# A change to a kernel

A Trainium2 kernel in raw Bass. Each change is traced through the code before it is run; then its result is given, and at the end why.

## The inputs

From the reference program:

~~~python
D_MODEL = 1024
BATCH = 1
SEQ = 512
DEPTH = 4
N_MIXERS = 3
SB_HEAD_DIM = 128
SB_HEADS = D_MODEL // SB_HEAD_DIM
DIFF_HALF_DIM = 128
DIFF_HEADS = D_MODEL // (2 * DIFF_HALF_DIM)
MEM_HEAD_DIM = 64
MEM_HEADS = 4
MEM_LEN = 256
MEM_WIDTH = MEM_HEADS * MEM_HEAD_DIM
MIX_WIDTH = D_MODEL
IN_WIDTH = 3 * MIX_WIDTH + MEM_WIDTH
OUT_IN_WIDTH = MIX_WIDTH + MEM_WIDTH
CONV_WIDTH = 3
D_FF = -(-8 * D_MODEL // (3 * 256)) * 256
BLOCK_Q = 128
N_DIFF = (DEPTH + 1) // 3
N_CONV = DEPTH // 3
NORM_EPS = 1e-6
HEAD_NORM_EPS = 1e-5
LAMBDA_STD = 0.1
DEPTH_2 = 1
D_A = D_MODEL
SGU_CHUNK = 128
SGU_GROUPS = 8
RWKV_HEAD = 64
D_B = D_MODEL
N_HEADS_B = D_B // RWKV_HEAD
LORA_W = _lora_dim(1.8, 0.5)
LORA_A = _lora_dim(1.8, 0.5)
LORA_G = _lora_dim(0.6, 0.8)
C_B = 3 * D_B + LORA_W + LORA_A + LORA_G
P_TOTAL = 2 * D_A + C_B + 2 * D_MODEL
D_FF_2 = 4 * D_MODEL
LN_EPS = 1e-5
GN_EPS = 64e-5
_first_inputs = second_inputs
_narrow_inputs = second_inputs
def setup_inputs(seed=0):
    out = dict(first_inputs(seed))
    for name, value in second_inputs(seed + 1).items():
        if name != "x":
            out[name + "_2"] = value
    return out
def setup_inputs(seed=0):
    import zlib
    import numpy as np
    out = dict(_drawn_inputs(seed))
    spreads = {}
    factors = {}
    for name, (base, spread) in spreads.items():
        noise = np.random.default_rng([zlib.crc32(name.encode()), seed]).standard_normal(out[name].shape)
        drawn = base * np.exp(spread * noise) if base else spread * noise
        out[name] = __import__('jax').numpy.asarray(drawn.astype(out[name].dtype))
    for name, factor in factors.items():
        out[name] = (out[name] * factor).astype(out[name].dtype)
    return out
~~~

## The kernel

This version passes the check below. Parts that the changes do not touch are left out, as marked.

~~~python
import math
from contextlib import ExitStack
import numpy as np
import concourse.bass as bass
from concourse import mybir
F32 = mybir.dt.float32
F32R = mybir.dt.float32r
ALU = mybir.AluOpType
ACT = mybir.ActivationFunctionType
AX = mybir.AxisListType
S_ = 512
D = 1024
KT = D // 128
# ... lines 14 to 27 left out
K_END = 2565
# ... lines 29 to 52 left out
class Tally:
    def __init__(self, handle):
        self.handle, self.n, self.value, self.counted = handle, 0, {}, False
    def up(self, *keys, by=1):
        self.n += by
        for k in keys:
            self.value[k] = self.n
        return self.handle, by
    def at(self, key):
        return self.handle, self.value[key] if self.counted else 0
    def now(self):
        return self.handle, self.n
class Nothing:
    def then_inc(self, sem, by):
        return self
class Engine:
    def __init__(self, e):
        self.e, self.passed, self.table = e, {}, None
    def wait_ge(self, sem, value):
        if self.e is not None and self.passed.get(id(sem), 0) < value:
            self.passed[id(sem)] = value
            self.e.wait_ge(sem, value)
    def mm(self, out, l, r, start, stop, skip=False):
        return self.e.matmul(out, l, r, start=start, stop=stop, skip_group_check=skip) if self.e else Nothing()
    def tp(self, out, in_, ident):
        return self.e.transpose(out, in_, ident) if self.e else Nothing()
    def act(self, out, in_, func, scale=1.0, bias=0.0, accum=None):
        if not self.e:
            return Nothing()
        table = TABLES.get(func)
        if table and table != self.table:
            self.table = table
            if table == EXPSET:
                self.e.preload_act_table_set(EXPSET)
        if func == ACT.Copy:
            return self.e.activation(out, in_, func, scale=scale)
        return self.e.activation(out, in_, func, bias=bias, scale=scale, accum_out=accum)
    def tt(self, out, a, b, op):
        return self.e.tensor_tensor(out, a, b, op) if self.e else Nothing()
# ... lines 92 to 95 left out
    def stt(self, out, a, s, b, op0, op1):
        return self.e.scalar_tensor_tensor(out=out, in0=a, scalar=s, in1=b, op0=op0, op1=op1) if self.e else Nothing()
    def cp(self, out, in_):
        return self.e.tensor_copy(out, in_) if self.e else Nothing()
# ... lines 100 to 116 left out
    def dma(self, out, in_):
        return self.e.dma_start(out, in_) if self.e else Nothing()
# ... lines 119 to 124 left out
        for k0, kc, src, a0 in parts:
            j = -(-kc // -(-kc // (USZ // width)))
            self.parts += [(k0 + x, min(j, kc - x), src, a0 + x) for x in range(0, kc, j)]
        self.width, self.form, self.ntok, self.norm, self.bank, self.needs, self.gives, self.arg = (
            width, form, ntok, norm, bank, tuple(needs), tuple(gives), arg)
        self.lat, self.later, self.dve = lat, tuple(later), dve
class Step:
    def __init__(self, name, *args, pe=0.0, lat=0.0, far=3.0, act=0.0, dve=0.0, pool=0.0, wait=0.15, gap=0.1, hold=False, needs=(),
                 gives=(), group=None, last=False):
        self.name, self.args, self.pe, self.lat, self.far, self.needs, self.gives = name, args, pe, lat, far, tuple(needs), tuple(gives)
        self.parts, self.wait, self.gap, self.hold = (act, dve, pool), wait, gap, hold
        self.group, self.last = group, last
def job_steps(job, grain=2):
    out = []
    for cg in range(job.c0, job.c0 + job.ncols, job.width):
# ... lines 140 to 143 left out
        for pi, (k0, kc, src, a0) in enumerate(job.parts):
            for mi in range(tiles):
                for ka in range(0, kc, grain):
# ... lines 147 to 149 left out
                    out.append(Step("mm", job, cg, pi, mi, ka, kb, pe=cols * (kb - ka), group=(job.name, cg, pi), last=last,
                                    needs=job.needs if cg == job.c0 and pi == 0 else job.later if pi else (),
                                    lat=job.lat if end else 0.0, act=tiles / 2 * 1.75 if end and job.form == "N" else 1.05 if mi == 0 and ka == 0 and grain > 1 else 0.0,
                                    dve=1.25 if mi == 0 and ka == 0 and not end else job.dve * tiles if end and job.form == "T" else 0.0,
                                    gives=job.gives if end and cg + job.width >= job.c0 + job.ncols else ()))
# ... lines 155 to 161 left out
def arrange(*chains, even=0):
    t, free, given, at, ready, holder, out = 0.0, [0.0] * 3, {}, [0] * len(chains), [0.0] * len(chains), None, []
    left = [sum(s.pe + s.lat for s in c) for c in chains]
    while any(i < len(c) for i, c in zip(at, chains)):
        best = None
        for n, c in enumerate(chains):
# ... lines 168 to 172 left out
            begin = max([t if s.pe else 0.0, ready[n]] + [given[x] for x in s.needs])
# ... lines 174 to 176 left out
        begin, _, n = best
# ... lines 178 to 199 left out
def stick_steps(l, heads, u):
    out = []
    for h in heads:
        out += [Step("stick_scores", l, h, u, pe=2.2, far=0.0, needs=[("qkv", l, h // 2)] + ([("head", l, h - 2)] if h > 1 else []),
                     gives=[("scored", l, h)])]
        for b in range(3):
            out += [Step("stick_log", l, h, u, b, far=0.0, act=(1.9, 1.9, 1.25)[b], gives=[("ln", l, h, b)])]
        for b in range(3):
            out += [Step("stick_plus", l, h, u, b, far=0.0, wait=0.0, dve=(0.7, 0.7, 0.42)[b], pool=(0.3, 0.55, 0.3)[b], needs=[("ln", l, h, b)],
                         gives=[("log", l, h, b)])]
        for b in range(3):
            out += [Step("stick_high", l, h, u, b, far=0.0, wait=0.0, act=(0.6, 0.6, 0.35)[b], needs=[("log", l, h, b)], gives=[("high", l, h, b)])]
        for b in range(3):
            out += [Step("stick_low", l, h, u, b, far=0.0, wait=0.0, dve=(0.69, 0.69, 0.42)[b], needs=[("high", l, h, b)],
                         gives=[("split", l, h, b)])]
        out += [Step("stick_sums", l, h, u, pe=2.6, far=0.0, act=1.4, pool=1.0, needs=[("split", l, h, b) for b in range(3)],
                     gives=[("exp", l, h)]),
                Step("stick_values", l, h, u, pe=2.2, far=0.0, act=0.6, dve=0.69, needs=[("exp", l, h)] + ([("mem", l)] if h >= 4 else []),
                     gives=[("head", l, h)])]
    return out
def diff_steps(l, heads, u):
    out = []
    for h in heads:
        def scores(q):
            w = 0.27 * (q + 1)
            return [Step("diff_scores", l, h, q, 0, u, pe=0.22 * (q + 1), dve=w + 0.4, needs=[("qkv", l, h)] if q == 3 else []),
                    Step("diff_scores", l, h, q, 1, u, pe=0.22 * (q + 1), far=0.0, dve=w + 0.4, gap=0.6 + 0.11 * (q + 1),
                         gives=[("exp", l, h, q)] + ([("scored", l, h)] if q == 0 else []))]
        def turn(q):
            return [Step("diff_probs", l, h, q, u, far=0.0, wait=0.0, dve=0.7 + 0.2 * (q + 1), needs=[("exp", l, h, q)], gives=[("probs", l, h, q)]),
# ... lines 230 to 234 left out
def mem_steps(l):
    out = []
    for n in range(4):
        out += [Step("mem_scores", l, n, pe=0.9, far=0.0, dve=1.6, gap=3.2, gives=[("mem_exp", l, n)], needs=[("mq", l)] if n == 0 else []),
                Step("mem_probs", l, n, far=0.0, wait=0.0, dve=1.8, needs=[("mem_exp", l, n)], gives=[("mem_probs", l, n)]),
# ... lines 240 to 268 left out
def conv_jobs(l):
# ... lines 270 to 272 left out
    for g in range(4):
        jobs.append(Job(("cc", l, g), W, l, D + 256 * g, 256, a, "conv_c", norm=2 * l, arg=g))
        jobs.append(Job(("ch", l, g), W, l, 2 * D + 256 * g, 256, a, "conv_h", norm=2 * l, arg=g))
        jobs.append(Job(("cb", l, g), W, l, 256 * g, 256, a, "conv_b", norm=2 * l, arg=g, needs=[("mem", l)] if g >= 2 else [],
                        gives=[("head", l, 2 * g), ("head", l, 2 * g + 1)]))
# ... lines 278 to 296 left out
def pair_steps(p, u):
# ... lines 298 to 307 left out
    out += [vec("rw_lora", pe=2.6, dve=1.75, wait=1.9), vec("rw_unit", dve=0.5, gap=0.8, gives=[("kk2", p)])]
# ... lines 309 to 326 left out
    for ck in range(8):
        out += [vec("rw_step_a", ck, pe=0.25, dve=0.29, hold=True), vec("rw_step_b", ck, pe=0.6, dve=0.29, wait=-0.25, hold=True,
                                                                        lat=0.0 if ck < 7 else 1.2)]
    out += [vec("rw_out", pe=0.9, dve=0.75, gap=0.8, hold=True), Step("rw_var", p, u, pe=0.9, lat=1.6),
            vec("rw_end", dve=2.3, gives=[("end", p)])]
    return out
def held_jobs():
    W, a = ("w_in_2", 0), [(0, KT, "a", 0)]
    return [Job("held_v", W, "s", D, D, a, "held_v", form="N", norm=9, arg=0),
            Job("held_u", W, "s", 0, D, a, "held", norm=9, arg=8),
            Job("held_b", W, "s", C_GATE + D, D, a, "held", norm=9, arg=16),
            Job("held_a", W, "s", C_GATE, D, a, "held", norm=9, arg=24, gives=[("held",)])]
def mix_jobs(name, Wp, src, needs, later):
    return [Job((name, "mix", mp), (Wp, 0), "s", 256 * mp, 256, [(0, KT, src, 0)], "mix_" + name, norm=9, arg=mp,
                needs=needs, later=later, bank=[6, 7] if mp % 2 == 0 else [0, 1]) for mp in range(4)]
def the_order():
    stages = []
    def stage(ring, *chains, even=0):
        stages.append((ring, arrange(*chains, even=even)))
    order_mem = [Step("load_mem")]
    for l in range(DEPTH):
        W = ("w_mem_kv", l)
# ... lines 349 to 356 stand in the diff
        if KINDS[l] == 2:
            jobs = conv_jobs(l) + out_jobs(l)
            ring, sides = [0, 1, 2, 3], [mem_steps(l)]
        else:
            jobs = qkv_jobs(l) + out_jobs(l)
# ... lines 362 to 364 left out
        both = arrange(*sides, main[:8] + norm + main[8:])
        cut = next(i for i, s in enumerate(both) if s.name == "mm" and s.args[0].name == ("out", l, 1))
# ... lines 367 to 370 left out
        stage([0, 1, 2, 3], main[:8] + [Step("norm", 2 * l + 1, pe=2.5, lat=4.0)] + main[8:])
    stage([0], [Step("norm", 8), Step("first_end")])
# ... lines 373 to 375 left out
    stage([0, 1, 2, 3], lora[:8] + [Step("norm", 9)] + lora[8:])
    pairs = [[s for p in range(u, 8, 2) for s in pair_steps(p, u)] for u in range(2)]
    side = [Step("load_v", needs=[("end", 6)])]
    side += [Step("rw_store", p, far=0.0, dve=0.62, wait=0.7, hold=p == 7, needs=[("end", p)], gives=[("o", p)]) for p in range(8)]
# ... lines 380 to 399 left out
    order, plan, unit, bank = [], [], {}, {}
    for ring, steps in stages:
        turn, later = 0, []
        for s in steps:
# ... lines 404 to 411 left out
            if key not in unit:
# ... lines 413 to 415 left out
                order += [("split_high", unit[key] + AHEAD), ("split_low", unit[key] + AHEAD - 1)]
# ... lines 417 to 425 left out
                later = [("evict", job, cg, tile[2], bank[tile])]
# ... lines 427 to 431 left out
FLAT = [(0, 0, 512), (1, 512, 512), (2, 1024, 256)]
class Semaphores:
    def __init__(self, new):
        self.all = []
        def t(name):
# ... lines 437 to 442 stand in the diff
        self.x_spill, self.x_back, self.sgu_w_in, self.sgu_in = t("x_spill"), t("x_back"), t("sgu_w_in"), t("sgu_in")
        self.out = t("out")
        self.held_out = [t(f"held_out{i}") for i in range(2)]
        self.held_in, self.gate_in = [t(f"held_in{i}") for i in range(2)], [t(f"gate_in{i}") for i in range(4)]
        self.v_in, self.scan_in = [t(f"v_in{q}") for q in range(4)], t("scan_in")
        self.lora_in = [t(f"lora_in{u}") for u in range(2)]
        self.product, self.turned, self.meansq, self.attended = t("product"), t("turned"), t("meansq"), t("attended")
        self.rw_product = [t(f"rw_product{u}") for u in range(2)]
        self.weight_hi, self.norm_hi, self.square, self.rstd = t("weight_hi"), t("norm_hi"), t("square"), t("rstd")
        self.act_evict, self.act_attn, self.act_value, self.act_turn = t("act_evict"), t("act_attn"), t("act_value"), t("act_turn")
        self.rw_act = [t(f"rw_act{u}") for u in range(2)]
        self.weight_lo, self.norm_lo, self.evict, self.operand_lo = t("weight_lo"), t("norm_lo"), t("evict"), t("operand_lo")
        self.dve_attn, self.dve_value = t("dve_attn"), t("dve_value")
        self.rw_dve = [t(f"rw_dve{u}") for u in range(2)]
        self.zeros, self.square_sum, self.gated, self.diagonal = t("zeros"), t("square_sum"), t("gated"), t("diagonal")
# ... lines 458 to 460 left out
class Kernel:
    def __init__(self, d, m, P, sems, order, plan):
        self.d, self.m, self.P, self.S, self.order, self.plan = d, m, P, sems, order, plan
        self.c, self.v, self.st = m["c"], m["v"], m["st"]
        self.ident = m["c"][:, K_IDENT:K_IDENT + 128]
    def bank(self, b):
        return self.P[:, b, :]
    def const(self, k, n=128):
# ... lines 469 to 476 left out
    def operand(self, src):
        m = self.m
        if src in ("a", "mo", "sgu"):
            return m["aH"], m["aL"]
        if src == "mix":
            return m["mixH"], m["mixL"]
        if src == "mem":
            return m["memH"], m["memL"]
# ... lines 485 to 489 left out
def tensor_program(e, K):
    m, P, S, c = K.m, K.P, K.S, K.c
    ident, bank = K.ident, K.bank
    freed = {}
    def take(*banks):
        for b in banks:
            if b in freed:
                tally, key = freed[b]
# ... lines 498 to 519 stand in the diff
                e.wait_ge(*S.x_in[q].at(0))
            b = 4 + k % 2
            take(b)
            for i in range(4):
                t = e.tp(P[:, b, 128 * i:128 * i + 128], m["xn"][:, i, 128 * k:128 * k + 128], ident)
            t.then_inc(*S.turned.up(("x", k)))
            freed[b] = (S.evict, ("x", 0, k))
    def mm(job, cg, pi, mi, ka, kb, u, b):
        hi, lo = K.weights(u)
        k0, kc, src, a0 = job.parts[pi]
        H, L = K.operand(src)
        last_part = pi == len(job.parts) - 1
        if pi == 0 and ka == 0 and (job.form == "T" or mi % 2 == 0):
            take(b)
# ... lines 534 to 537 left out
        for k in range(ka, kb):
            if src == "a":
                e.wait_ge(*S.norm_lo.at((job.norm, k0 + k)))
            elif src == "mem":
                e.wait_ge(*S.norm_lo.at(("mem", k0 + k)))
            elif src == "mix" or src == "mo":
                e.wait_ge(*S.dve_value.at((job.l, k0 + k)))
            else:
                e.wait_ge(*S.operand_lo.at((src, job.l, k0 + k)))
# ... lines 547 to 574 left out
        freed[6] = freed[7] = (S.rstd, (n, "read"))
    def mem_norm():
        accm = m["memT"][:, 0, :]
        e.wait_ge(*S.const_in.at(0))
        e.wait_ge(*S.square_sum.at(("mem", KT - 1)))
        take(6, 7)
        e.mm(P[:, 7, 0:256], K.const(K_MEAN), accm, True, True)
        for q in range(2):
            t = e.mm(P[:, 6, q:q + 1], accm[:, 128 * q:128 * q + 128], K.const(K_MEAN, 1), True, True)
        t.then_inc(*S.meansq.up("mem"))
        freed[6] = freed[7] = (S.rstd, ("mem", "read"))
    def mem_lambda():
        e.wait_ge(*S.evict.at("lambda"))
        take(5)
        e.mm(P[:, 5, 0:2], K.const(K_ONES), K.st[:, 0:2], True, True).then_inc(*S.meansq.up("lambda"))
        freed[5] = (S.rstd, "lambda")
    def mem_scores(l, n):
# ... lines 592 to 595 left out
        for q in range(2):
            tok = 256 * (n % 2) + 128 * q
            for h in range(2):
                rows = slice(64 * h, 64 * h + 64)
                t = e.mm(P[:, 5 + h, 256 * q:256 * q + 256], m["mq"][rows, ht, tok:tok + 128], km[rows, 256 * ht:256 * ht + 256],
                         True, True)
        t.then_inc(*S.attended.up(("mem_scores", l, n)))
        freed[5] = freed[6] = (S.act_attn, ("mem_exp", l, n))
    def mem_turn(l, n):
        e.wait_ge(*S.dve_attn.at(("mem_probs", l, n)))
# ... lines 606 to 661 left out
        freed[B] = (S.dve_value, (l, h))
# ... lines 663 to 676 left out
        freed[b] = (S.act_attn, ("turned", l, h, q))
# ... lines 678 to 695 left out
        freed[b] = (S.act_attn, ("mean_read", l, h))
# ... lines 697 to 750 left out
    def rw_gram(p, u, n):
        A, js = m["rw"][u], ((2, 1), (0, 2))[n]
        src = (A["aa"], A["S2"])[n]
# ... lines 754 to 756 left out
        for ck in range(8):
            for h in range(2):
                rows = slice(64 * h, 64 * h + 64)
# ... lines 760 to 764 left out
    def rw_first(p, u):
        A = m["rw"][u]
        take(3 * u, 3 * u + 1)
        for ck in range(8):
            for h in range(2):
                rows, x = slice(64 * h, 64 * h + 64), ck % 2
# ... lines 771 to 855 left out
    def rw_step_a(p, u, ck):
        A, x, q = m["rw"][u], ck % 2, ck // 2
        rows, cs = slice(64 * x, 64 * x + 64), slice(64 * ck, 64 * ck + 64)
# ... lines 859 to 868 left out
    def rw_step_b(p, u, ck):
        A, x, q = m["rw"][u], ck % 2, ck // 2
        rows = slice(64 * x, 64 * x + 64)
# ... lines 872 to 886 left out
    def rw_out(p, u):
# ... lines 888 to 890 left out
        e.mm(bank(3 * u), K.const(K_BONES), m["rw"][u]["r"], True, True).then_inc(*S.rw_product[u].up((p, "mean")))
        rw_free(u, 0, S.rw_dve[u], (p, "centred"))
    def rw_var(p, u):
        e.wait_ge(*S.rw_act[u].at((p, "squared")))
        take(3 * u)
        e.mm(bank(3 * u), K.const(K_BONES), m["rw"][u]["k"], True, True).then_inc(*S.rw_product[u].up((p, "var")))
        rw_free(u, 0, S.rw_act[u], (p, "var_read"))
    def sgu_turn():
        e.wait_ge(*S.sgu_w_in.at(0))
        for b in range(2):
            take(4 + b)
            for i in range(4):
                t = e.tp(P[:, 4 + b, 128 * i:128 * i + 128], m["wsn"][:, 4 * b + i, :], ident)
            t.then_inc(*S.turned.up(("ws", b)))
            freed[4 + b] = (S.evict, ("ws", b))
    def sgu_mix(g):
# ... lines 907 to 909 left out
        take(b)
# ... lines 911 to 915 left out
        freed[b] = (S.evict, ("sgu_s", g))
    def finish():
        for k in range(KT):
            b = k % 4
            e.wait_ge(*S.evict.at(("y", k)))
            take(b)
            for q in range(4):
# ... lines 923 to 929 stand in the diff
                rw_first=rw_first, rw_level_a=rw_level_a, rw_level_b=rw_level_b, rw_level_c=rw_level_c, rw_init=rw_init,
                rw_solve=rw_solve, rw_start=rw_start, rw_step_a=rw_step_a, rw_step_b=rw_step_b, rw_out=rw_out, rw_var=rw_var, sgu_turn=sgu_turn,
                sgu_mix=sgu_mix, finish=finish, mm=mm)
    for name, *args in K.order:
        if name in todo:
            todo[name](*args)
def scalar_program(e, K):
    m, P, S, c, v, st = K.m, K.P, K.S, K.c, K.v, K.st
    bank = K.bank
    eps = lambda j: c[:, K_EPS + j:K_EPS + j + 1]
    def split_high(u):
        if u >= len(K.plan):
            return
        s, n = u % NSLOT, K.plan[u][2] * K.plan[u][4]
        e.wait_ge(*S.weights_in[s].at(u))
        if u >= NSLOT:
            e.wait_ge(*S.product.at(("unit", u - NSLOT)))
        e.act(m["hi"][s][:, 0:n], m["raw"][s][:, 0:n], ACT.Copy).then_inc(*S.weight_hi.up(u))
    def norm_tile(n, k):
# ... lines 949 to 955 left out
        if k == 0:
            e.act(m["acc"][:, :], x, ACT.Square).then_inc(*S.square.up((n, k)))
        else:
            if k > 2:
                e.wait_ge(*S.square_sum.at((n, k - 2)))
            e.act((m["sq"][:, :], m["scr"][:, 3, :])[k % 2], x, ACT.Square).then_inc(*S.square.up((n, k)))
# ... lines 962 to 997 stand in the diff
        e.act(R, o, ACT.Ln, 1.0, eps(0)).then_inc(*S.rstd.up())
        first = S.rstd.now()
        e.act(rc, oc, ACT.Ln, 1.0, eps(0)).then_inc(*S.rstd.up((key, "read")))
        second = S.rstd.now()
        e.wait_ge(*first)
# ... lines 1003 to 1007 left out
    def mem_norm():
        e.wait_ge(*S.const_in.at(0))
        e.act(m["cR"][:, :], c[:, K_NTRI:K_NTRI + 256], ACT.Copy).then_inc(*S.act_evict.up("signs"))
        rsqrt2("mem", m["memT"][:, 1, :], P[:, 7, 0:256], st[:, 6:8], P[:, 6, 0:2])
    def mem_lambda():
        e.wait_ge(*S.meansq.at("lambda"))
        e.act(st[:, 2:4], P[:, 5, 0:2], ACT.Exp).then_inc(*S.rstd.up("lambda"))
    def evict(job, cg, tile, b):
        o, key, post = bank(b), (job.name, cg, tile), job.post
        mt = (cg - (0 if job.post in ("add", "x") else job.c0)) // 128 + tile
        if post == "memv":
            kv = m["kvs"][:, job.arg % 2, :]
            e.wait_ge(*S.product.at(key))
            e.wait_ge(*S.rstd.at("mem"))
# ... lines 1022 to 1090 left out
    def mem_scores(l, h):
# ... lines 1092 to 1108 left out
    def stick_log(l, h, u, n):
# ... lines 1110 to 1115 left out
        e.wait_ge(*S.act_attn.now())
        e.act(a, a, ACT.Exp, -1.0).then_inc(*S.act_attn.up())
        e.wait_ge(*S.act_attn.now())
# ... lines 1119 to 1237 left out
    def rw_out(p, u):
# ... lines 1239 to 1243 left out
        e.act(A["k"], A["r"], ACT.Square).then_inc(*mine.up((p, "squared")))
    def rw_var(p, u):
# ... lines 1246 to 1248 left out
        e.wait_ge(*mine.now())
# ... lines 1250 to 1275 left out
    def sgu_inverse():
# ... lines 1277 to 1279 left out
        e.wait_ge(*S.act_turn.now())
        e.act(a[:, :, 2], a[:, :, 2], ACT.Exp, -0.5).then_inc(*S.act_turn.up("ln"))
    def finish():
        for k in range(KT):
            e.wait_ge(*S.turned.at(("y", k)))
            e.act(m["y"][:, :, 128 * k:128 * k + 128], bank(k % 4).rearrange("p (q n) -> p q n", q=4), ACT.Copy
                  ).then_inc(*S.act_evict.up(("y", k)))
    todo = dict(load_mem=load_mem, load_x=load_x, norm=norm, mem_norm=mem_norm, mem_lambda=mem_lambda, mem_scores=mem_scores, mem_turn=mem_turn,
# ... lines 1288 to 1292 left out
                sgu_inverse=sgu_inverse, sgu_mix=sgu_mix, finish=finish, split_high=split_high, evict=evict)
    for name, *args in K.order:
        if name in todo:
            todo[name](*args)
def vector_program(e, K):
    m, P, S, c, v, st = K.m, K.P, K.S, K.c, K.v, K.st
    bank = K.bank
    written = {}
    lam0 = 0.8 - 0.6 * math.exp(-0.3)
    def split_low(u):
        if u >= len(K.plan) or u < AHEAD and u < S.weight_lo.n:
            return
        s, n = u % NSLOT, K.plan[u][2] * K.plan[u][4]
        e.wait_ge(*S.weight_hi.at(u))
        e.tt(m["lo"][s][:, 0:n], m["raw"][s][:, 0:n], m["hi"][s][:, 0:n].bitcast(F32), ALU.subtract).then_inc(*S.weight_lo.up(u))
    def norm_low(n, k):
        gc = GAIN[n]
        if gc is not None:
            e.wait_ge(*S.norm_hi.at((n, k)))
# ... lines 1312 to 1328 stand in the diff
            e.cp(m["x"][:, k, :], bank(4 + k % 2)).then_inc(*S.evict.up(("x", 0, k)))
# ... lines 1330 to 1339 stand in the diff
        e.tt(st[:, 4:5], st[:, 3:4], st[:, 2:3], ALU.subtract).then_inc(*S.evict.up())
        e.wait_ge(*S.evict.now())
        e.ts(st[:, 4:5], st[:, 4:5], -lam0, None, ALU.add)
        e.ts(v[:, 108:110], v[:, 108:110], 1.0 - lam0, None, ALU.mult).then_inc(*S.evict.up("lambda set"))
    def evict(job, cg, tile, b):
        o, key, post, R = bank(b), (job.name, cg, tile), job.post, m["R"][:, :]
# ... lines 1346 to 1349 left out
        if post == "memk":
            e.wait_ge(*S.rstd.at("mem"))
            if job.arg >= 2:
                e.wait_ge(*S.kv_out[job.arg - 2].at(0))
            e.tt(m["kvs"][:, job.arg % 2, MEM * mt:MEM * mt + MEM], o[:, 0:MEM], m["memT"][:, 1, :], ALU.mult).then_inc(*S.evict.up(key))
# ... lines 1355 to 1382 left out
        elif post == "conv_h":
# ... lines 1384 to 1388 left out
            e.wait_ge(*S.evict.now())
            e.ts(y, u[:, 2:514], v[:, 80 + ch:81 + ch], None, ALU.mult).then_inc(*S.dve_attn.up())
            e.wait_ge(*S.dve_attn.now())
            e.stt(y, u[:, 1:513], v[:, 72 + ch:73 + ch], y, ALU.mult, ALU.add).then_inc(*S.dve_attn.up())
            e.wait_ge(*S.dve_attn.now())
            e.stt(y, u[:, 0:512], v[:, 64 + ch:65 + ch], y, ALU.mult, ALU.add).then_inc(*S.dve_attn.up(("conv", job.l, ch)))
        elif post == "conv_b":
# ... lines 1396 to 1399 left out
            e.tt(m["mixL"][:, ch, :], y, m["mixH"][:, ch, :].bitcast(F32), ALU.subtract).then_inc(*S.dve_value.up((job.l, ch)))
# ... lines 1401 to 1403 left out
        elif post in ("ffn_up", "ffn2"):
# ... lines 1405 to 1408 left out
            else:
                e.wait_ge(*S.rstd.at(job.norm))
                e.tt(w, o, R, ALU.mult).then_inc(*S.evict.up(key))
                e.wait_ge(*S.evict.now())
                e.stt(y, w, 0.0, w, ALU.max, ALU.mult).then_inc(*S.evict.up(("y",) + key))
            e.wait_ge(*S.act_turn.at(key))
            e.tt(m["bL"][:, f % 16, :], y, m["bH"][:, f % 16, :].bitcast(F32), ALU.subtract).then_inc(*S.operand_lo.up(("b", job.l, f)))
# ... lines 1416 to 1424 left out
        elif post == "shift":
# ... lines 1426 to 1430 left out
            e.wait_ge(*S.evict.now())
            e.ts(A[name], tmp, v[:, 256 + 8 * j + p:257 + 8 * j + p], None, ALU.mult).then_inc(*S.rw_dve[u].up())
            e.wait_ge(*S.rw_dve[u].now())
# ... lines 1434 to 1444 left out
        elif post == "mix_a":
# ... lines 1446 to 1449 left out
            e.wait_ge(*S.evict.now())
# ... lines 1451 to 1459 left out
    def mem_scores(l, h):
# ... lines 1461 to 1465 left out
    def mem_probs(l, h):
# ... lines 1467 to 1599 left out
    def rw_first(p, u):
# ... lines 1601 to 1605 left out
        e.wait_ge(*mine.now())
# ... lines 1607 to 1609 left out
        e.wait_ge(*mine.now())
# ... lines 1611 to 1629 left out
    def rw_solve(p, u):
        A, mine = m["rw"][u], S.rw_dve[u]
        e.wait_ge(*S.rw_product[u].at((p, "WT")))
        for x in range(2):
            e.cp(parity(A["lwd"], x), q8(P[:, 3 * u + 1 + x, 0:256])).then_inc(*mine.up((p, "WT", x)))
        e.memset(A["St"][:, :], 0.0).then_inc(*mine.up((p, "S", 0)))
    def rw_step_a(p, u, ck):
        A, q, rows = m["rw"][u], ck // 2, slice(64 * (ck % 2), 64 * (ck % 2) + 64)
        e.wait_ge(*S.rw_product[u].at((p, "Y", ck)))
        e.tt(A["Y"][rows, :].rearrange("p (h f) -> p h f", h=2), P[rows, 3 * u + 1:3 * u + 3, 256:320],
             A["cs"].rearrange("p (h q f) -> p h q f", h=2, f=64)[rows, ::1 - 2 * (ck % 2), q, :], ALU.add).then_inc(*S.rw_dve[u].up((p, "Y", ck)))
# ... lines 1641 to 1646 left out
    def rw_out(p, u):
        A, mine = m["rw"][u], S.rw_dve[u]
        e.wait_ge(*S.rw_product[u].at((p, "O", 7)))
        e.cp(parity(A["r"], 1), q8(P[:, 3 * u + 2, 0:256])).then_inc(*mine.up((p, "O1")))
        e.wait_ge(*S.rw_product[u].at((p, "mean")))
        e.stt(A["r"], bank(3 * u), -1.0 / 64, A["r"], ALU.mult, ALU.add).then_inc(*mine.up((p, "centred")))
    def rw_end(p, u):
        A, mine = m["rw"][u], S.rw_dve[u]
        e.wait_ge(*S.rw_act[u].at((p, "inv")))
        e.stt(A["r"], A["r"], K.vec(6, p), A["k"], ALU.mult, ALU.mult).then_inc(*mine.up())
        e.wait_ge(*mine.now())
        e.stt(A["r"], A["r"], K.vec(7, p), A["v"], ALU.add, ALU.add).then_inc(*mine.up())
        e.wait_ge(*mine.now())
        e.wait_ge(*S.x_spill.at(0))
        e.tt(m["o"][:, p, :], A["r"], A["g"], ALU.mult).then_inc(*mine.up((p, "o")))
    def rw_store(p):
# ... lines 1663 to 1665 left out
        e.tt(m["bL"][:, p, :], m["o"][:, p, :], m["bH"][:, p, :].bitcast(F32), ALU.subtract).then_inc(*S.operand_lo.up(("rw", "s", p)))
    def sgu_turn():
        up = c[:, K_UP:K_UP + 128].unsqueeze(1).to_broadcast([128, 4, 128])
        for b in range(2):
            e.wait_ge(*S.turned.at(("ws", b)))
            e.tt(m["wsT"][:, 4 * b:4 * b + 4, :], bank(4 + b).rearrange("p (g i) -> p g i", g=4), up, ALU.mult
                 ).then_inc(*S.evict.up(("ws", b)))
    def sgu_stats(q):
# ... lines 1674 to 1678 left out
        e.wait_ge(*S.evict.now())
        e.aggr(ag, bs).then_inc(*S.evict.up(("aggr", q)))
    def sgu_norm(q, j):
# ... lines 1682 to 1684 left out
        e.stt(y, y, ag[:, 0:1], m["lnw"][:, n], ALU.subtract, ALU.mult).then_inc(*S.evict.up())
        e.wait_ge(*S.act_turn.at("ln"))
        e.wait_ge(*S.evict.now())
        e.stt(y, y, rs, m["lnb"][:, n], ALU.mult, ALU.add).then_inc(*S.evict.up(("ln", q, j)))
# ... lines 1689 to 1699 left out
    def sgu_low(g):
        e.wait_ge(*S.act_turn.at(("sgu", g)))
        e.tt(m["aL"][:, g, :], (m["acc"], m["sq"])[g % 2][:, :], m["aH"][:, g, :].bitcast(F32), ALU.subtract
             ).then_inc(*S.operand_lo.up(("sgu", "s", g)))
    def finish():
        e.wait_ge(*S.rstd.at(11))
        for k in range(KT):
# ... lines 1707 to 1713 stand in the diff
                rw_level_b=rw_level_b, rw_level_c=rw_level_c, rw_solve=rw_solve, rw_step_a=rw_step_a, rw_step_b=rw_step_b,
                rw_out=rw_out, rw_end=rw_end, rw_store=rw_store, sgu_turn=sgu_turn, sgu_stats=sgu_stats,
                sgu_norm=sgu_norm, sgu_mix=sgu_mix, finish=finish, split_low=split_low, evict=evict)
    for name, *args in K.order:
        if name in todo:
            todo[name](*args)
def pool_program(e, K):
    m, S = K.m, K.S
    R = m["R"][:, :]
    def square_sum(n, k, acc, sq):
        e.wait_ge(*S.square.at((n, k)))
# ... lines 1725 to 1727 left out
    def load_mem():
        e.memset(m["rows"][:, :, :], 0.0).then_inc(*S.zeros.up("rows"))
        for k in range(1, KT):
            square_sum("mem", k, m["memT"][:, 0, :], m["memT"][:, k, :])
    def load_x(k):
# ... lines 1733 to 1766 left out
    todo = dict(load_mem=load_mem, load_x=load_x, first_end=first_end, evict=evict, stick_plus=stick_plus, stick_sums=stick_sums)
    for name, *args in K.order:
        if name in todo:
            todo[name](*args)
def sync_program(e, K):
    m, d, S = K.m, K.d, K.S
    def fetch(u):
        if u < len(K.plan):
# ... lines 1775 to 1778 left out
            e.dma(m["raw"][s][:, 0:n].rearrange("p (k n) -> p k n", n=w),
                  d[W[0]][W[1], k0 * 128:(k0 + kc) * 128, c0:c0 + w].rearrange("(k p) n -> p k n", p=128)
                  ).then_inc(*S.weights_in[s].up(u, by=16))
    def split_low(u):
        if u > 2:
            fetch(u + NSLOT)
    def load_mem():
        xs = d["x"][0].rearrange("(t p) d -> p t d", p=128)
        e.dma(m["c"][:, 0:128], d["const"][:, 0:128]).then_inc(*S.ident_in.up(0, by=16))
        e.dma(m["memn"][:, :, :], d["mem"][0].rearrange("(t p) d -> p t d", p=128)).then_inc(*S.mem_in.up(0, by=16))
# ... lines 1789 to 1799 stand in the diff
        e.dma(d["kv"][l], m["kvs"][:, l % 2, :]).then_inc(*S.kv_out[l].up(0, by=16))
    def reload(l):
        e.dma(m["kv"][:, :, :].rearrange("p a n -> p (a n)"), d["kv"][l]).then_inc(*S.kv_in.up(l, by=16))
    def mem_first():
        for l in range(DEPTH):
            e.wait_ge(*S.kv_out[l].at(0))
        reload(0)
    def mem_values(l, h):
        if h == 0 and l == KINDS.index(1) + 1:
            e.wait_ge(*S.attended.at(("turn", l - 1, 2, 0)))
            e.dma(m["c"][:, K_SCAN:K_SCAN + 512], d["const"][:, K_SCAN:K_SCAN + 512]).then_inc(*S.scan_in.up(0, by=16))
# ... lines 1811 to 1813 left out
    def first_end():
        for k in range(KT):
            e.wait_ge(*S.evict.at(("x", 9, k)))
        e.dma(d["spill"].rearrange("p (k n) -> p k n", n=S_), m["x"][:, :, :]).then_inc(*S.x_spill.up(0, by=16))
    def rw_begin(p, u):
# ... lines 1819 to 1823 left out
        e.dma(lw[0:64, 0, :], d["w_lora_w_2"][0, :, here]).then_inc(*S.lora_in[u].up(by=16))
        e.dma(lw[64:128, 0, :], d["a_lora_w_2"][0, :, here]).then_inc(*S.lora_in[u].up(by=16))
        e.dma(lw[:, 1, :], d["g_lora_w_2"][0, 0:128, here]).then_inc(*S.lora_in[u].up(by=16))
        e.dma(lw[0:32, 2, :], d["g_lora_w_2"][0, 128:160, here]).then_inc(*S.lora_in[u].up(p, by=16))
    def evict(job, cg, tile, b):
        if job.post == "held_v":
            i = 2 * (cg - D) // 256 + tile
            e.wait_ge(*S.act_evict.at((job.name, cg, tile)))
            e.dma(d["held_v"][:, 2 * tile:2 * tile + 2, cg - D:cg - D + 256], m["hold"][i % 2].rearrange("p (j n) -> p j n", j=2)
                  ).then_inc(*S.held_out[i % 2].up(i, by=16))
        elif job.post == "held":
            i = job.arg + (cg - job.c0) // 128 + tile
            e.wait_ge(*S.evict.at((job.name, cg, tile)))
            e.dma(d["held"][i - 8], m["hold"][i % 2]).then_inc(*S.held_out[i % 2].up(i, by=16))
# ... lines 1838 to 1841 left out
    def load_v():
# ... lines 1843 to 1845 left out
        for q in range(4):
            e.dma(m["vg"][:, q, :], d["held_v"][:, q, :]).then_inc(*S.v_in[q].up(0, by=16))
    def load_u(g):
# ... lines 1849 to 1853 left out
        e.dma(m["hold"][g % 2], d["held"][g]).then_inc(*S.held_in[g % 2].up(g, by=16))
# ... lines 1855 to 1857 left out
    def load_gate(i):
# ... lines 1859 to 1869 left out
        e.dma(m["scr"][:, i % 4, :], d["held"][8 + i]).then_inc(*S.gate_in[i % 4].up(i, by=16))
    def sgu_load():
        e.wait_ge(*S.rw_dve[1].at((7, "o")))
        e.dma(m["wsn"][:, :, :], d["sgu_w_2"][0].rearrange("g i j -> i g j")).then_inc(*S.sgu_w_in.up(0, by=16))
        e.dma(m["lnw"][:, :], d["sgu_ln_w_2"][0:1, :].to_broadcast([128, D])).then_inc(*S.sgu_in.up(by=16))
        e.dma(m["lnb"][:, :], d["sgu_ln_b_2"][0:1, :].to_broadcast([128, D])).then_inc(*S.sgu_in.up(by=16))
        e.dma(m["sb"][0:1, :], d["sgu_b_2"].rearrange("a g i -> a (g i)")).then_inc(*S.sgu_in.up(0, by=16))
# ... lines 1877 to 1882 left out
    def load_x_back():
        for k in range(KT):
            e.wait_ge(*S.operand_lo.at(("rw", "s", k)))
        e.dma(m["x"][:, :, :], d["spill"].rearrange("p (k n) -> p k n", n=S_)).then_inc(*S.x_back.up(0, by=16))
    def finish():
        o = d["out"][0].rearrange("(t p) d -> p t d", p=128)
        for k in range(1, KT, 2):
            e.wait_ge(*S.act_evict.at(("y", k)))
            e.dma(o[:, :, 128 * k - 128:128 * k + 128], m["y"][:, :, 128 * k - 128:128 * k + 128]).then_inc(*S.out.up(k, by=16))
        e.wait_ge(*S.out.now())
    todo = dict(load_mem=load_mem, mem_store=mem_store, mem_first=mem_first, mem_values=mem_values, first_end=first_end,
# ... lines 1894 to 1898 left out
def memory_map(nc):
    pos = [(int(nc.sbuf_base) + 63) // 64 * 64]
    m = {}
    def at(name, shape, dt=F32, off=None):
        n = 4 * int(np.prod(shape))
        o = pos[0] if off is None else off
        if off is None:
            pos[0] += (n + 63) // 64 * 64
        m[name] = nc.alloc_sbuf_tensor_at(name, [128] + list(shape), dt, offset=o)
        return o
# ... lines 1909 to 1917 left out
    big = at("bH", [16, S_], F32R)
    bL = at("bL", [16, S_], F32R)
    cc = at("c", [K_END])
    at("v", [384])
    at("st", [48])
# ... lines 1923 to 1926 left out
    at("sq", [S_])
    at("scr", [4, S_])
    ex = pos[0]
    exn = int(nc.sbuf_usable_end) // 64 * 64 - ex
    at("xn", [4, D], off=big)
# ... lines 1932 to 1937 stand in the diff
    at("mixH", [8, S_], F32R, off=big)
    at("mixL", [8, S_], F32R, off=big + 16384)
    at("mp", [4, 256], off=big + 16384 + 8192)
    at("mpT", [2, S_], off=big + 16384 + 12288)
    at("q", [4, S_], off=big + 32768)
    at("k", [4, S_], off=big + 40960)
    at("vn", [2, 4, 256], off=big + 49152)
    at("mq", [2, S_], off=big + 57344)
# ... lines 1946 to 1951 left out
    at("ds1", [2, S_], off=big + 61440)
# ... lines 1953 to 1957 left out
    at("cc", [2, S_], off=big + 32768)
# ... lines 1959 to 1965 left out
        at(n, sh, off=r[0])
# ... lines 1967 to 1995 left out
def second_order_program(nc, d):
    m = memory_map(nc)
    order, plan = the_order()
    with ExitStack() as ctx:
        psum = ctx.enter_context(nc.psum_tensor("P", [128, 8, 512], F32))
        S = Semaphores(lambda name: ctx.enter_context(nc.semaphore(name)))
        K = Kernel(d, m, psum, S, order, plan)
# ... lines 2003 to 2025 left out
def kernel(**inputs):
# ... lines 2027 to 2036 left out
    d["const"] = nc.dram_tensor("const_dram", c.shape, F32, kind="ExternalInput").ap()
# ... lines 2038 to 2045 left out
~~~

## The check

Each version is built for the chip and then run in the instruction-level simulator with its race detector on. The run must end, and the outputs must be finite and agree with the reference within bounds. A version can fail by a data race, a semaphore race, a deadlock, NaN or inf, wrong values, a read of memory that it has not written, or a refusal by the build. The simulator fills memory that was never written with NaN and refuses most reads of bytes that still belong to an earlier tile.

## Change 1, to the kernel above

~~~diff
--- before.py
+++ after.py
@@ -349,8 +349,8 @@
         order_mem += job_steps(Job(("memk", l), W, l, 0, 256, [(0, KT, "mem", 0)], "memk", norm="mem", arg=l))
         order_mem += job_steps(Job(("memv", l), W, l, 256, 256, [(0, KT, "mem", 0)], "memv", form="N", ntok=2, norm="mem", arg=l))
         order_mem += [Step("mem_store", l)]
-    load = [Step("begin", lat=12.0)] + [Step("load_x", k, pe=0.45, lat=1.5) for k in range(KT + 1)]
-    stage([0, 1, 2, 3], load, order_mem[:9] + [Step("mem_norm")] + order_mem[9:13] + [Step("mem_lambda")] + order_mem[13:])
+    load = [Step("begin", lat=13.0), Step("turn_rows", pe=0.35, lat=1.0, gives=["rows"])] + [Step("load_x", k, pe=0.45, lat=1.5) for k in range(KT + 1)]
+    stage([0, 1, 2, 3], load, order_mem[:9] + [Step("mem_norm")] + order_mem[9:13] + [Step("mem_lambda", needs=["rows"])] + order_mem[13:])
     stage([0], [Step("mem_first")])
     for l in range(DEPTH):
         norm = [Step("norm", 2 * l, pe=2.5, lat=4.0)]
@@ -437,6 +437,7 @@
             self.all.append(Tally(new(name)))
             return self.all[-1]
         self.ident_in, self.rows_in, self.mem_in, self.const_in = t("ident_in"), t("rows_in"), t("mem_in"), t("const_in")
+        self.gain_in = t("gain_in")
         self.x_in = [t(f"x_in{q}") for q in range(4)]
         self.weights_in = [t(f"weights_in{s}") for s in range(NSLOT)]
         self.kv_out, self.kv_in = [t(f"kv_out{l}") for l in range(DEPTH)], t("kv_in")
@@ -498,22 +499,24 @@
                 e.wait_ge(*tally.at(key))
     def load_mem():
         e.wait_ge(*S.ident_in.at(0))
+        e.wait_ge(*S.gain_in.at(0))
+        e.tp(P[:, 3, 0:8], m["gain"][0:8, :], ident[0:8, 0:8]).then_inc(*S.turned.up("gain"))
+        freed[3] = (S.evict, "gain")
         e.wait_ge(*S.mem_in.at(0))
         for k in range(KT):
-            if k == KT - 1:
-                turn_rows()
-                take(0)
-            b = (1 + k) % 8
+            b = 4 + k // 2
             for i in range(2):
-                t = e.tp(P[:, b, 128 * i:128 * i + 128], m["memn"][:, i, 128 * k:128 * k + 128], ident)
-            t.then_inc(*S.turned.up(("mem", k)))
-            freed[b] = (S.norm_lo, ("mem", k))
+                t = e.tp(P[:, b, 256 * (k % 2) + 128 * i:256 * (k % 2) + 128 * i + 128], m["memn"][:, i, 128 * k:128 * k + 128], ident)
+            if k % 2:
+                t.then_inc(*S.turned.up(("mem", k)))
+                freed[b] = (S.norm_lo, ("mem", k))
     def turn_rows():
         e.wait_ge(*S.rows_in.at(0))
+        take(5)
         for i in range(3):
-            t = e.tp(P[:, 0, 128 * i:128 * i + 128], m["rows"][:, i, :], ident)
+            t = e.tp(P[:, 5, 128 * i:128 * i + 128], m["rows"][:, i, :], ident)
         t.then_inc(*S.turned.up("rows"))
-        freed[0] = (S.evict, "rows")
+        freed[5] = (S.evict, "rows")
     def load_x(k):
         if k < KT:
             for q in range(4):
@@ -923,7 +926,7 @@
                 t = e.tp(P[:, b, 128 * q:128 * q + 128], m["x"][:, k, 128 * q:128 * q + 128], ident)
             t.then_inc(*S.turned.up(("y", k)))
             freed[b] = (S.act_evict, ("y", k))
-    todo = dict(load_mem=load_mem, load_x=load_x, norm=norm, mem_norm=mem_norm, mem_lambda=mem_lambda, mem_scores=mem_scores,
+    todo = dict(load_mem=load_mem, turn_rows=turn_rows, load_x=load_x, norm=norm, mem_norm=mem_norm, mem_lambda=mem_lambda, mem_scores=mem_scores,
                 mem_turn=mem_turn, mem_values=mem_values, stick_scores=stick_scores, stick_sums=stick_sums, stick_values=stick_values,
                 diff_scores=diff_scores, diff_turn=diff_turn, diff_values=diff_values, diff_mean=diff_mean,
                 rw_lora=rw_lora, rw_square=rw_square, rw_turn_v=rw_turn_v, rw_decay=rw_decay, rw_turn=rw_turn, rw_gram=rw_gram,
@@ -962,36 +965,20 @@
         if gc is not None and not k:
             high()
     def load_mem():
-        rows, d = m["rows"], K.d
-        e.wait_ge(*S.zeros.at("rows"))
-        def put(t, r, src, n=128):
-            k = src.shape[0] // n
-            e.dma(rows[r:r + k, t, 0:n], src.rearrange("(r p) -> r p", p=n)).then_inc(*S.rows_in.up(0, by=16))
-        put(0, 88, d["g_mem"])
-        put(0, 0, d["g_mix"].rearrange("a n -> (a n)"))
-        put(0, 32, d["g_ffn"].rearrange("a n -> (a n)"))
-        put(0, 64, d["conv_w"].rearrange("a j n -> (a j n)"))
-        put(0, 96, d["g_final"])
-        for j, n in enumerate(("lam_q1", "lam_k1", "lam_q2", "lam_k2")):
-            put(0, 104 + j, d[n][0])
-        put(0, 108, d["g_diff_head"][0])
-        for j, n in enumerate(("g_mix_2", "w0_2", "a0_2", "k_k_2", "k_a_2", "r_k_2", "ln_x_w_2", "ln_x_b_2", "g_ffn_2")):
-            put(1, 8 * j, d[n][0])
-        put(1, 72, d["g_final_2"])
-        for j in range(2):
-            put(2, 32 * j, d["shift_b_2"][0, j, 0:26 * 128])
-            put(2, 32 * j + 26, d["shift_b_2"][0, j, 26 * 128:3360], 32)
+        e.dma(m["gain"][0:8, :], K.d["g_mem"].rearrange("(k p) -> k p", p=128)).then_inc(*S.gain_in.up(0, by=16))
         split_high(0)
-        e.wait_ge(*S.evict.at("rows"))
+        e.wait_ge(*S.evict.at("gain"))
         for k in range(KT):
-            o = P[:, (1 + k) % 8, 0:256]
-            e.wait_ge(*S.turned.at(("mem", k)))
+            o = P[:, 4 + k // 2, 256 * (k % 2):256 * (k % 2) + 256]
+            e.wait_ge(*S.turned.at(("mem", k | 1)))
             e.act(m["memH"][:, k, :], o, ACT.Copy, v[:, 88 + k:89 + k]).then_inc(*S.norm_hi.up(("mem", k)))
-            e.act(m["memT"][:, k, :], o, ACT.Square).then_inc(*S.square.up(("mem", k)))
-            if k in (1, 3):
-                split_high(1 + k // 2)
+            if k in (3, 5):
+                split_high(k // 2)
+        for k in range(KT):
+            e.act(m["memT"][:, k, :], P[:, 4 + k // 2, 256 * (k % 2):256 * (k % 2) + 256], ACT.Square).then_inc(*S.square.up(("mem", k)))
     def load_x(k):
         if k < KT:
+            e.wait_ge(*S.evict.at("rows"))
             norm_tile(0, k)
     def rsqrt2(key, R, o, rc, oc):
         e.wait_ge(*S.meansq.at(key))
@@ -1312,17 +1299,25 @@
             e.stt(m["aL"][:, k, :], m["x"][:, k, :], v[:, gc + k:gc + k + 1], m["aH"][:, k, :].bitcast(F32), ALU.mult, ALU.subtract
                   ).then_inc(*S.norm_lo.up((n, k)))
     def load_mem():
-        e.wait_ge(*S.turned.at("rows"))
-        e.cp(v[:, :], P[:, 0, 0:384]).then_inc(*S.evict.up("rows"))
+        e.wait_ge(*S.turned.at("gain"))
+        e.cp(v[:, 88:96], P[:, 3, 0:8]).then_inc(*S.evict.up("gain"))
+        split_low(0)
         for k in range(KT):
-            o, g = P[:, (1 + k) % 8, 0:256], v[:, 88 + k:89 + k]
-            if k == 2:
-                split_low(0)
             e.wait_ge(*S.norm_hi.at(("mem", k)))
-            e.wait_ge(*S.square.at(("mem", k)))
-            e.stt(m["memL"][:, k, :], o, g, m["memH"][:, k, :].bitcast(F32), ALU.mult, ALU.subtract).then_inc(*S.norm_lo.up(("mem", k)))
+            o = P[:, 4 + k // 2, 256 * (k % 2):256 * (k % 2) + 256]
+            if k % 2:
+                e.wait_ge(*S.square.at(("mem", k)))
+            e.stt(m["memL"][:, k, :], o, v[:, 88 + k:89 + k], m["memH"][:, k, :].bitcast(F32), ALU.mult, ALU.subtract
+                  ).then_inc(*S.norm_lo.up(("mem", k)))
         split_low(1)
         split_low(2)
+    def turn_rows():
+        e.wait_ge(*S.turned.at("rows"))
+        e.cp(v[:, 0:88], P[:, 5, 0:88])
+        e.cp(v[:, 96:384], P[:, 5, 96:384]).then_inc(*S.evict.up("rows"))
+        e.wait_ge(*S.evict.now())
+        e.tt(st[:, 0:1], v[:, 104:105], v[:, 105:106], ALU.mult)
+        e.tt(st[:, 1:2], v[:, 106:107], v[:, 107:108], ALU.mult).then_inc(*S.evict.up("lambda"))
     def load_x(k):
         if k < KT:
             e.wait_ge(*S.turned.at(("x", k)))
@@ -1330,10 +1325,6 @@
             written[k] = ("x", 0, k)
         if k:
             norm_low(0, k - 1)
-    def mem_norm():
-        e.wait_ge(*S.evict.at("rows"))
-        e.tt(st[:, 0:1], v[:, 104:105], v[:, 105:106], ALU.mult)
-        e.tt(st[:, 1:2], v[:, 106:107], v[:, 107:108], ALU.mult).then_inc(*S.evict.up("lambda"))
     def mem_lambda():
         e.wait_ge(*S.const_in.at(0))
         e.wait_ge(*S.rstd.at("lambda"))
@@ -1707,7 +1698,7 @@
             x = m["x"][:, k, :]
             e.wait_ge(*S.evict.at(written[k]))
             e.stt(x, x, v[:, 200 + k:201 + k], m["R"][:, :], ALU.mult, ALU.mult).then_inc(*S.evict.up(("y", k)))
-    todo = dict(load_mem=load_mem, load_x=load_x, mem_norm=mem_norm, mem_lambda=mem_lambda, mem_scores=mem_scores, mem_probs=mem_probs,
+    todo = dict(load_mem=load_mem, turn_rows=turn_rows, load_x=load_x, mem_lambda=mem_lambda, mem_scores=mem_scores, mem_probs=mem_probs,
                 mem_values=mem_values, stick_plus=stick_plus, stick_low=stick_low, stick_values=stick_values, diff_scores=diff_scores,
                 diff_probs=diff_probs, diff_mean=diff_mean, first_end=first_end, rw_lora=rw_lora, rw_unit=rw_unit,
                 rw_norm=rw_norm, rw_key=rw_key, rw_bonus=rw_bonus, rw_decay=rw_decay, rw_scale=rw_scale, rw_gram=rw_gram, rw_first=rw_first, rw_level_a=rw_level_a,
@@ -1789,11 +1780,31 @@
         fetch(0)
         fetch(1)
         fetch(2)
-        e.dma(m["c"][:, 128:K_END], d["const"][:, 128:K_END]).then_inc(*S.const_in.up(0, by=16))
         for q in range(4):
             e.dma(m["xn"][:, q, :], xs[:, q, :]).then_inc(*S.x_in[q].up(0, by=16))
+        load_rows()
+        e.dma(m["c"][:, 128:K_END], d["const"][:, 128:K_END]).then_inc(*S.const_in.up(0, by=16))
         for u in range(3, 7):
             fetch(u)
+    def load_rows():
+        rows = m["rows"]
+        e.wait_ge(*S.zeros.at("rows"))
+        def put(t, r, src, n=128):
+            k = src.shape[0] // n
+            e.dma(rows[r:r + k, t, 0:n], src.rearrange("(r p) -> r p", p=n)).then_inc(*S.rows_in.up(0, by=16))
+        put(0, 0, d["g_mix"].rearrange("a n -> (a n)"))
+        put(0, 32, d["g_ffn"].rearrange("a n -> (a n)"))
+        put(0, 64, d["conv_w"].rearrange("a j n -> (a j n)"))
+        put(0, 96, d["g_final"])
+        for j, n in enumerate(("lam_q1", "lam_k1", "lam_q2", "lam_k2")):
+            put(0, 104 + j, d[n][0])
+        put(0, 108, d["g_diff_head"][0])
+        for j, n in enumerate(("g_mix_2", "w0_2", "a0_2", "k_k_2", "k_a_2", "r_k_2", "ln_x_w_2", "ln_x_b_2", "g_ffn_2")):
+            put(1, 8 * j, d[n][0])
+        put(1, 72, d["g_final_2"])
+        for j in range(2):
+            put(2, 32 * j, d["shift_b_2"][0, j, 0:26 * 128])
+            put(2, 32 * j + 26, d["shift_b_2"][0, j, 26 * 128:3360], 32)
     def mem_store(l):
         e.wait_ge(*S.evict.at((("memk", l), 0, 1)))
         e.wait_ge(*S.act_evict.at((("memv", l), 256, 0)))
@@ -1932,6 +1943,7 @@
     at("memn", [2, D], off=big + 16384)
     at("memT", [KT, MEM], off=big + 24576)
     at("rows", [3, 128], off=big + 32768)
+    at("gain", [128], off=big + 32768 + 1536)
     at("memH", [KT, MEM], F32R, off=big + 40960)
     at("memL", [KT, MEM], F32R, off=big + 49152)
     at("kvs", [2, 1024], off=big + 57344)
~~~

### Trace

1. Hunks in order.
- Schedule: new step `turn_rows` after `begin`, and `mem_lambda` needs `"rows"`.
- Semaphores: new `gain_in`.
- Tensor: gain transpose into bank 3, mem transposes packed two per bank in 4..7, `turn_rows` in bank 5, todo entry.
- Scalar: row DMAs removed, gain DMA added. Copies and squares become two loops. `load_x` waits `evict("rows")`.
- Vector: `v[:, 88:96]` from bank 3, new `turn_rows`, `mem_norm` removed, todo entry.
- Sync: `load_rows` after `x_in`, constants later.
- Map: `gain`, 512 bytes at `big+34304`.

2. Memory. `rows` holds 3*128*4 = 1536 bytes from `big+32768` to `big+34304`. `gain` ends at `big+34816` and `memH` starts at `big+40960`. `gain` lies inside the existing overlay, so total space does not grow. The Pool memset names only `rows` and cannot touch `gain`. Could the later `q` at `big+32768` overwrite `rows` before it is turned? `turn_rows` is in the first stage, and the `q` projections come in later stages. PE runs matmuls in program order (the Trainium skill's TensorE page), and an eviction of `q` needs a later product. That closes it.

3. Gain path. The DMA fills `gain[0:8,:]` with 8*128 values of `g_mem` and raises `gain_in` to 16. PE waits for that and for `ident_in`, then transposes [8,128] with `ident[0:8, 0:8]` into `P[:, 3, 0:8]`. The operands start on partition 0 in SBUF and the output is fp32 PSUM, which is legal. Only the eight written partitions are read. Vector waits `turned("gain")` and copies to `v[:, 88:96]`, so column 88+k holds chunk k, as the old row 88+k did. Scalar waits `evict("gain")` before using column 88. Vector's own scalar use of 88+k follows `norm_hi(("mem", k))`, which scalar raises after that wait. Ordered.

4. Is bank 3 reused too early? `freed[3] = (S.evict, "gain")`, and matmuls call `take(b)`. Closed by the copy's increment.

5. Mem transposes by hand. k=0: bank 4, columns 0..255, no increment. k=1: bank 4, columns 256..511, then `turned(("mem",1))`. k=3: bank 5. k=7: bank 7. Scalar waits `("mem", k | 1)`: 1,1,3,3,5,5,7,7, all keys that exist. No printed line waits on an even key any more. PE has therefore finished a whole bank before scalar reads it, and there is no PE/scalar overlap.

6. Scalar and vector over the same bank. Scalar issues copies 0..7, with `split_high(1)` after k=3 and `split_high(2)` after k=5, then squares 0..7. Vector k=0 waits only `norm_hi(("mem",0))` and can read bank 4 columns 0..255 while scalar copies k=1 out of the same bank. Vector k=1 waits `square(("mem",1))`. Vector k=2 then reads bank 5 while scalar may square k=2 or 3 there. The old code waited on the square every time. Is this a fault? Both sides read PSUM, and their writes go to separate buffers (`memL`, `memH`, `memT`). The bytes cannot race. The Trainium skill's PSUM page warns that ScalarE and VectorE reads of one bank and quadrant together raise a collision on silicon. Whether the simulator's detector reports read against read is not shown. This stays a risk.

7. Is each bank released after both readers? `freed[b]` is `norm_lo` of the odd k, whose vector instruction waited for `square` of that odd k. Squares 0..k come earlier on scalar's FIFO, and the count needs them all. So taking bank 5 for rows (`norm_lo` mem 3) comes after squares 2 and 3 and both vector reads. Banks 6 and 7 for `mem_norm` follow mem 5 and 7. Closed.

8. Deadlock? Vector k=1 waits for a square that comes after all eight copies. Copies wait only for PE and `evict("gain")`, and PE's loop waits only for `mem_in`, `gain_in` and `ident_in`. `split_high(0..2)` need fetches 0..2, issued before sync's `zeros` wait. Vector's `split_low(0)` needs `weight_hi(0)`, raised before scalar waits for gain. Pool's memset is its first load instruction. No cycle.

9. Pool: `square_sum("mem", k, …)` waits `square(("mem", k))`, still raised for all k in order. For k=1 the count is 2, so `memT` tiles 0 and 1 are both written. Scalar's later write to `memT[:,1,:]` follows `meansq("mem")`. Closed.

10. Rows path. Sync waits `zeros("rows")`, then issues the puts; PE waits for the total of `rows_in`, so partial counts do not matter. Row 88..95 of tile 0 has no put but was zeroed by the memset. Vector copies 0:88 and 96:384, so the gain columns survive. `conv_w` covers rows 64..87 (24 rows), which agrees with the split.

11. The first of those two copies has no increment. The second does, on the same strict FIFO, and the following wait covers `v[:, 104:108]`, written by the second. Scalar's `load_x` waits `evict("rows")`, so `norm_tile` gains are ready. Vector `norm_low` follows `norm_hi` from scalar. The removed vector `mem_norm` carried only the wait and the two products, now in `turn_rows`, which still raises `"lambda"`.

12. Could the step order break this? `begin` has latency 13, while `load_mem` has no needs and starts at 0, so `load_mem` comes first as far as the printed part of `arrange` shows. `turn_rows` precedes `load_x` in its chain, and `mem_lambda` has `needs=["rows"]`. All engines walk one order.

13. Bank 5 afterwards: `turn_rows` frees it on `evict("rows")`, `load_x` k=1 takes it, and `mem_lambda` takes it and frees it on `rstd("lambda")`. Each of these writers calls `take`. Closed.

14. Constants come later. Tensor and scalar `mem_norm` and vector `mem_lambda` each wait `const_in`; tensor `mem_lambda` follows its own `mem_norm` in the chain. The `ident` columns 0..127 come by a separate DMA. `load_rows` is a closure defined before sync's steps run, and `d` and `m` are in its scope. Closed.

15. Weighing. Data, counts, releases and initialisation all close. The riskiest new access is vector's even-k read of a bank that scalar is still reading. For bytes it is read against read, and `S.square.at(("mem", k))` at odd k closes the release. A simulator that reports read/read bank conflicts would fail it as B. The forecast is a pass with that reservation.

Verdict before the run: it passes the check (chance of passing: 69 in 100).

### Result

The version failed with a data race.

~~~text
PsumBankConflict: PSUM bank conflict (core 0): DVE READ(P) and the earlier Activation READ(P) both use PSUM bank 4, partitions 0-31, and nothing orders them: the earlier instruction is Activation instruction #4 and engine DVE is only synchronized with Activation instructions through #3.
Prior Instruction I-22957 : ACT Activation out=[dt.float32r@memH_80_set+256:[[2048, 128], [1, 256]]] in=[dt.float32@P_set+2304:[[4096, 128], [1, 256]], 0, dt.float32@v_67_set+89:[[384, 128], [1, 1]], 0] func=ActivationFunctionType.Copy  update:S[norm_hi]++1
Current Instruction I-27239 : DVE TensorScalarPtr wait:S[norm_hi]>=1 out=[dt.float32r@memL_81_set:[[2048, 128], [1, 256]]] in=[dt.float32@P_set+2048:[[4096, 128], [1, 256]], dt.float32@v_67_set+88:[[384, 128], [1, 1]], dt.float32@memH_80_set:[[2048, 128], [1, 256]]] op0=AluOpType.mult reverse0=False op1=AluOpType.subtract reverse1=False apply_transpose=False is_tensor_scalar_addr=False is_scalar_tensor_tensor=True is_tensor_tensor_scan=False negate_second_output=False  update:S[norm_lo]++1
~~~

## Trying a fix

Step 6 found it: DVE I-27239 is vector's k=0 read, released by `norm_hi`>=1; Activation I-22957 is scalar's k=1 copy in bank 4. Later even reads can meet copies or squares too. Every vector read needs the bank's last square, `("mem", k | 1)`.

~~~diff
--- before.py
+++ after.py
@@ -1306,6 +1306,5 @@
             e.wait_ge(*S.norm_hi.at(("mem", k)))
             o = P[:, 4 + k // 2, 256 * (k % 2):256 * (k % 2) + 256]
-            if k % 2:
-                e.wait_ge(*S.square.at(("mem", k)))
+            e.wait_ge(*S.square.at(("mem", k | 1)))
             e.stt(m["memL"][:, k, :], o, v[:, 88 + k:89 + k], m["memH"][:, k, :].bitcast(F32), ALU.mult, ALU.subtract
                   ).then_inc(*S.norm_lo.up(("mem", k)))
~~~

Scalar's last read of each mem bank is the odd square, so waiting for counts 2, 4, 6 and 8 puts both vector reads after all scalar reads there. Scalar's copies and squares wait for nothing that vector does in this loop, so no cycle arises. Counts and space stay unchanged. The remaining risk is a fault hidden later, in the new rows path, the separate gain columns or the delayed constants, whose printed waits close. Chance of passing: 86 in 100.

The patched version passed the check.

The pass confirms that waiting for `square` of `("mem", k | 1)` orders both vector reads of a packed bank after scalar's last read there; it was not run on a chip. The patch cures the fault and keeps two chunks per bank. It gives up vector's start before the squares: its k=0 read now follows all eight copies and squares 0 and 1. One sentence before the run is too broad: a later even read could meet only squares, not copies, because vector's k=1 wait for `square` of `("mem", 1)` already comes after all eight copies. Only the k=0 read could meet a copy.

## Why change 1 failed

The deciding rule is on the Trainium skill's PSUM page: two engines may not access one bank and quadrant at once, reads against reads and disjoint columns included. Before the change each chunk had its own bank, its square came straight after its copy, and vector waited for that square.

A chip can be harmed: the page measured such read pairs raising `PSUM_COLLISION` (status 1004), mostly with wrong data. Whether the two overlap depends on timing.

The trace in hindsight. Step 6 found the exact pair and then kept it only as a risk, with "The bytes cannot race" and "Whether the simulator's detector reports read against read is not shown." The check as printed does not name PSUM bank conflicts, so that doubt was fair. But the PSUM page that the step cited includes reads against reads, so an unordered pair on one bank was a fault of the kernel whatever the detector reports, and step 15 should not have weighed it as a likely pass.

Step 15 called the odd-k square wait the line that closes the release. That holds for PE. But vector reaches that wait only after the even-k read of the same bank, so it cannot put that read after the bank's squares; the patched version makes the even-k read wait for the same square. Step 5's "no PE/scalar overlap" holds but covers only that pair. Step 7's account of release is also sound, so the fault was in weighing, not in tracing.

To carry over. When a change packs two tiles into one PSUM bank, check every pair of engines touching the same quadrant of that bank, reads against reads and disjoint columns included, for a semaphore that orders them. A wait that was enough with one tile per bank may not cover the other tile's accesses.
